# A change to a kernel

A Trainium2 kernel in Tile. Each change is traced through the code before it is run; then its result is given, and at the end why.

## The inputs

From the reference program:

~~~python
D_MODEL = 1024
BATCH = 1
SEQ = 256
DEPTH = 2
CHUNK = 64
N_A = DEPTH // 2
N_B = DEPTH - N_A
N_DENSE = (DEPTH + 1) // 2
N_MOE = DEPTH // 2
GMLP_CHUNK = 128
A_FFN = 6 * D_MODEL
A_HALF = A_FFN // 2
A_GROUPS = 8
A_GROUP_DIM = A_HALF // A_GROUPS
B_HEAD_DIM = 64
B_HEADS = D_MODEL // B_HEAD_DIM
Q_BLOCK = 128
D_FF = ((8 * D_MODEL // 3 + 255) // 256) * 256
N_EXPERTS = 8
TOP_K = 2
D_EXPERT = 7 * D_MODEL // 2
RMS_EPS = 1e-6
NEG_INF = -1e30
DEPTH_2 = 1
MIX_WIDTH = D_MODEL
ATT_HEADS = 8
ATT_HEAD_DIM = 64
ATT_W = ATT_HEADS * ATT_HEAD_DIM
ROPE_DIM = ATT_HEAD_DIM // 4
ROPE_THETA = 500000.0
MOBA_BLOCK = 256
MOBA_TOPK = 3
Q_BLOCK_2 = 64
MLSTM_HEADS = 4
MLSTM_QK_DIM = 64
MLSTM_V_DIM = 128
ML_QK_W = MLSTM_HEADS * MLSTM_QK_DIM
ML_V_W = MLSTM_HEADS * MLSTM_V_DIM
MLSTM_CHUNK = 64
D_FF_2 = 4 * D_MODEL
EPS = 1e-6
IN_SPLITS = (ATT_W, ATT_W, ATT_W, ML_QK_W, ML_QK_W, ML_V_W, ML_V_W, MLSTM_HEADS, MLSTM_HEADS)
_drawn_inputs = setup_inputs
def setup_inputs(seed=0):
    out = dict(first_inputs(seed))
    for name, value in second_inputs(seed + 1).items():
        if name != "x":
            out[name + "_2"] = value
    return out
def setup_inputs(seed=0):
    import zlib
    import numpy as np
    out = dict(_drawn_inputs(seed))
    spreads = {}
    factors = {'kv_norm_g': 8.0,
     'kv_b_f': 2.775,
     'k_norm_g': 2.831,
     'b_norm_g': 3.402,
     'q_norm_g': 8.0,
     'b_igate_2': 64.0,
     'g_mlstm_out_2': 66.917,
     'g_mix_post_2': 54.525,
     'g_mlp_pre_2': 55.826,
     'g_mlp_post_2': 84.64,
     'm_norm_g': 4.067}
    for name, (base, spread) in spreads.items():
        noise = np.random.default_rng([zlib.crc32(name.encode()), seed]).standard_normal(out[name].shape)
        drawn = base * np.exp(spread * noise) if base else spread * noise
        out[name] = __import__('jax').numpy.asarray(drawn.astype(out[name].dtype))
    for name, factor in factors.items():
        out[name] = (out[name] * factor).astype(out[name].dtype)
    return out
~~~

## The kernel

This version passes the check below. Parts that the changes do not touch are left out, as marked.

~~~python
import math
from contextlib import ExitStack
from fractions import Fraction
import numpy as np
import concourse.bass as bass
import concourse.tile as tile
from concourse import mybir
from concourse._compat import with_exitstack
F32 = mybir.dt.float32
F32R = mybir.dt.float32r
I32 = mybir.dt.int32
AF = mybir.ActivationFunctionType
OP = mybir.AluOpType
AX = mybir.AxisListType
D = 1024
KD = D // 128
NT = 2
# ... lines 18 to 23 left out
CAP = 96
# ... lines 25 to 32 left out
):
    nc = tc.nc
    ACT, DVE, PE, POOL = nc.scalar, nc.vector, nc.tensor, nc.gpsimd
    const = ctx.enter_context(tc.tile_pool(name="const", bufs=1))
    small = ctx.enter_context(tc.tile_pool(name="small", bufs=4))
    comm = ctx.enter_context(tc.tile_pool(name="comm", bufs=2))
    wp = ctx.enter_context(tc.tile_pool(name="wp", bufs=3))
# ... lines 40 to 42 left out
    def pi():
        return ps_i.tile([128, 512], F32, name="pi")
    def pt():
        return ps_t.tile([128, 512], F32, name="pt")
    def po():
        return ps_o.tile([128, 512], F32, name="po")
# ... lines 49 to 51 left out
    h = [const.tile([128, D], F32, name=f"h{t}") for t in range(NT)]
    def load_h(t):
        nc.sync.dma_start(h[t], x[0, t * 128:(t + 1) * 128, :])
    g_a = comm.tile([128, D], F32, name="gb")
# ... lines 56 to 61 left out
    first = small.tile([128, 1], F32, name="first", bufs=1)
    ACT.activation(first, ident[:, 0:1], AF.Square)
    POOL.affine_select(ident, ident, pattern=[[1, 128]], compare_op=OP.is_equal, fill=0.0,
                       base=0, channel_multiplier=-1)
    tri = const.tile([128, 128], F32, name="tri")
    POOL.memset(tri, 1.0)
    POOL.affine_select(tri, tri, pattern=[[1, 128]], compare_op=OP.is_ge, fill=0.0,
                       base=0, channel_multiplier=-1)
# ... lines 70 to 73 left out
    POOL.affine_select(maskb, maskb, pattern=[[-1, 128]], compare_op=OP.is_ge,
                       fill=NEG, base=0, channel_multiplier=1)
# ... lines 76 to 85 left out
    def rsqrt(ss, n, inv_d, out=None):
        v = small.tile([128, 32], F32, name="rs_v", bufs=2)[:, :n]
        w = small.tile([128, 32], F32, name="rs_w", bufs=2)[:, :n]
        i = small.tile([128, 32], I32, name="rs_i", bufs=2)[:, :n]
        t = small.tile([128, 32], F32, name="rs_t", bufs=2)[:, :n]
        y = small.tile([128, 32], F32, name="rs_y")[:, :n] if out is None else out
# ... lines 92 to 94 left out
        DVE.tensor_scalar(i, v.bitcast(I32), 1, None, op0=OP.logical_shift_right)
# ... lines 96 to 105 left out
        DVE.scalar_tensor_tensor(y, t, 2.38924456, y, op0=OP.add, op1=OP.mult)
        vyy(v)
        DVE.scalar_tensor_tensor(t, t, -10.0 / 3.0, t, op0=OP.add, op1=OP.mult)
        DVE.scalar_tensor_tensor(y, t, 5.0, y, op0=OP.add, op1=OP.mult)
        return y
    def log_sigmoid(dst, src, shape):
        def tmp(nm):
            return small.tile([128, 32], F32, name=nm, bufs=1)[:, :shape]
        a, e, s, s2, p = tmp("ls_a"), tmp("ls_e"), tmp("ls_s"), tmp("ls_s2"), tmp("ls_p")
        DVE.scalar_tensor_tensor(a, src, -1.0, src, op0=OP.mult, op1=OP.max)
        ACT.activation(e, a, AF.Exp, scale=-1.0)
        DVE.tensor_scalar(s, e, 2.0, None, op0=OP.add)
# ... lines 118 to 125 left out
        DVE.tensor_scalar(a, src, 0.0, None, op0=OP.min)
        DVE.tensor_sub(dst, a, p)
    class Unit:
        def __init__(self, K, N, pieces, kk=None, lazy=False, pool=None, spare=None):
            self.K, self.N, self.pieces, self.pool = K, N, pieces, pool
            self.raws, self.parts, self.done, self.k, self.at, self.ring = [], [], 0, 0, 0, []
            self.kk = 1024 // N if pool is not None or spare is not None else kk or 2048 // N
            while self.k < K and spare != []:
                self.load(spare.pop(0) if spare else None)
            if not lazy:
                self.split()
        def load(self, spare=None):
            N, k0 = self.N, self.k
            k1 = self.k = min(self.K, k0 + self.kk)
            if self.pool is not None:
                raw = comm.tile([128, 1024], F32, name="xn")
            elif spare is not None:
                sp, tag, bufs = spare
                raw = sp.tile([128, 1024], F32, name=tag, bufs=bufs)
            else:
                raw = wp.tile([128, 2048], F32, name="raw", bufs=raw_bufs)
            view = raw[:, :(k1 - k0) * N].rearrange("p (k n) -> p k n", n=N)
            for n0, n1, src in self.pieces:
                queue = nc.sync if self.pool is None else POOL
                queue.dma_start(view[:, :, n0:n1],
                                src[128 * k0:128 * k1, :].rearrange("(k p) n -> p k n", p=128))
            self.raws.append((raw, (k1 - k0) * N))
            self.ring.append(self.pool is None and spare is None)
        def split(self, one=1.0, after=0, sub=DVE):
# ... lines 155 to 160 left out
            for raw, w in self.raws[self.done:]:
                view = raw[:, :w].rearrange("p (k n) -> p k n", n=self.N)
                nk = w // self.N
                for k0 in range(0, nk, ks):
                    k1 = min(nk, k0 + ks)
                    if self.pool is not None:
                        hi = self.pool.tile([128, 1024], F32R, name="yhi", bufs=1)
# ... lines 168 to 171 left out
                    m = (k1 - k0) * self.N
                    hi, lo = (a[:, :m].rearrange("p (k n) -> p k n", n=self.N) for a in (hi, lo))
                    split(hi, lo, view[:, k0:k1], sub, one if len(self.parts) >= after else 1.0)
                    self.parts += [(hi[:, k], lo[:, k]) for k in range(k1 - k0)]
# ... lines 176 to 198 left out
    def proj(ps, xT, unit, K=KD):
        hi, lo = xT
        for k in range(K):
            PE.matmul(ps, hi[:, k, :], unit.hi(k), start=(k == 0), stop=False)
            PE.matmul(ps, hi[:, k, :], unit.lo(k), start=False, stop=False)
            PE.matmul(ps, lo[:, k, :], unit.hi(k), start=False, stop=(k == K - 1))
    def outproj(o, zT, unit, K, first, last, u0=0, mid=None):
        hi, lo = zT
        for ns in ((0,), (1,)) if last else ((0, 1),):
            if ns == (1,) and mid is not None:
                mid()
            for k in range(K):
                st, sp = first and k == 0, last and k == K - 1
                for n in ns:
                    c = slice(n * 512, n * 512 + 512)
                    PE.matmul(o[n], hi[:, k, :], unit.hi(u0 + k)[:, c], start=st, stop=False)
# ... lines 215 to 218 left out
    def transpose_split(hi, lo, src, K):
        for k0 in range(0, K, 4):
            kn = min(4, K - k0)
            p = pt().rearrange("p (k n) -> p k n", k=4)
            for k in range(kn):
                PE.transpose(p[:, k, :], src[:, (k0 + k) * 128:(k0 + k + 1) * 128], ident)
            split(hi[:, k0:k0 + kn, :], lo[:, k0:k0 + kn, :], p[:, :kn, :])
    def transpose_steps(hi, lo, src, K, bank):
        p, n = [], src.shape[0]
        def step(k):
            if k == 0:
                p.append(bank().rearrange("p (k n) -> p k n", k=4))
# ... lines 231 to 234 left out
    def run(steps):
        for f in steps:
            f()
    def gain(src_row, eng=None):
        g = comm.tile([128, D], F32, name="gb")
        bcast_row(g, src_row, eng)
        return g
    def ones_after(x):
        one = small.tile([128, 1], F32, name="one_after", bufs=2)
        DVE.tensor_scalar(one, x, 0.0, 1.0, op0=OP.mult, op1=OP.add)
        return one
    rstd = [None, None]
    def scaled(t, g, o=None, f=None):
        hg = comm.tile([128, D], F32, name="xn")
# ... lines 249 to 256 left out
    def scaled_T(hg):
        hi = comm.tile([128, KD, 128], F32R, name="xThi")
        lo = comm.tile([128, KD, 128], F32R, name="xTlo")
        transpose_split(hi, lo, hg, KD)
        return hi, lo
    def row_rstd(t, scr=None, both=False):
        if t == 0:
            rstd[0] = small.tile([128, NT], F32, name="rstd", bufs=3)
            rstd[1] = small.tile([128, NT], F32, name="rsum", bufs=2)
        scr = comm.tile([128, D], F32, name="xn") if scr is None else scr
        ts = slice(t, t + 1)
        ACT.activation(scr, h[t], AF.Square, accum_out=rstd[1][:, ts])
        if both:
            ts = slice(0, NT)
        if not both or t == NT - 1:
            rsqrt(rstd[1][:, ts], ts.stop - ts.start, 1.0 / D, rstd[0][:, ts])
    def rs(t):
        return rstd[0][:, t:t + 1]
    def prep(t, g, o=None, f=None, both=False):
        xT = scaled_T(scaled(t, g, o, f))
        row_rstd(t, both=both)
# ... lines 278 to 281 left out
    with tc.tile_pool(name="pa", bufs=2) as pa:
        load_h(1)
        units = [Unit(KD, 512, [(0, 512, a_w_in[0][:, A_HALF:A_HALF + 512])], kk=2, lazy=True)]
        xT = [prep(t, g_a, both=True) for t in range(NT)]
# ... lines 286 to 298 left out
        ssv = small.tile([128, 8, 8], F32, name="rk_gt", bufs=1)[:, 0:NT, 0:6]
        for c in range(6):
            un = units[0] if c == 0 else Unit(
                KD, 512, [(0, 512, a_w_in[0][:, A_HALF + 512 * c:A_HALF + 512 * c + 512])], kk=2 if c == 1 else None)
            for t in range(NT):
                p = pi()
# ... lines 305 to 310 left out
            if c == 1:
                g_f = gain(f_norm_g[0])
                p = pt()
# ... lines 314 to 317 left out
        ssum = small.tile([128, NT], F32, name="ssum")
        DVE.reduce_sum(ssum, ssv, axis=AX.X)
        rv = rsqrt(ssum, NT, 1.0 / A_HALF)
        o = [[po(), po()] for _ in range(NT)]
        prev = None
        def a_unit(g):
            return Unit(3, D, [(0, D, a_w_out[0][384 * g:384 * g + 384, :])])
        for g in range(8):
            c = slice(384 * g, 384 * g + 384)
            un = Unit(KD, 384, [(0, 384, a_w_in[0][:, c])], kk=4)
# ... lines 328 to 330 left out
            for t in range(NT):
                p = pi()
# ... lines 333 to 336 left out
            for t in range(NT):
# ... lines 338 to 341 left out
                p = pt()[:, :384]
# ... lines 343 to 365 left out
    def rotary(pool):
# ... lines 367 to 386 left out
        for _ in range(6):
            sc = Fraction(2) ** (11 - math.floor(math.log2(float(left))))
            part = Fraction(math.floor(left * sc)) / sc
            chunks.append(float(part))
            left -= part
        for part in reversed(chunks):
            for a in (alo, ahi.bitcast(F32)):
                DVE.tensor_scalar(pr, a, part, None, op0=OP.mult)
# ... lines 395 to 398 left out
        ACT.activation(sin[:, :, 0, :], acc, AF.Sin, scale=2.0 * math.pi)
        DVE.scalar_tensor_tensor(acc, acc, -1.0, acc, op0=OP.mult, op1=OP.max)
        DVE.tensor_scalar(acc, acc, -1.0, 0.25, op0=OP.mult, op1=OP.add)
        ACT.activation(cos[:, :, 0, :], acc, AF.Sin, scale=2.0 * math.pi)
    with tc.tile_pool(name="pf", bufs=2) as pf:
        g_b = gain(b_norm_g[0])
        o = [[po(), po()] for _ in range(NT)]
        prev = None
        NJ = D_FF // 256
        def f_unit(j):
            return Unit(2, D, [(0, D, f_w_out[0][256 * j:256 * j + 256, :])])
        for j in range(NJ):
            un = Unit(KD, 512, [(0, 256, f_w_in[0][:, 256 * j:256 * j + 256]),
                                (256, 512, f_w_in[0][:, D_FF + 256 * j:D_FF + 256 * j + 256])])
            zs = []
            for t in range(NT):
                p = pi()
# ... lines 416 to 440 left out
    def av_T(dst, p, ncol):
        q = pt()
# ... lines 443 to 457 left out
    def key_rows(pool, name, w, both):
        wa, wb = w[:, 0], w[:, 1]
        p = pt()[:, :256]
        PE.matmul(p, wa[:, 0, :], tri_ones, start=True, stop=False)
        if both:
# ... lines 463 to 469 left out
    def add_row(dst, r, rows, first):
        PE.matmul(dst, pair[:, r:r + 1].to_broadcast([128, 128]), rows, start=first, stop=True)
    def attention(pool, half, qT, kT, vv, o_dst, cum=None, lg_bufs=6):
        sums = [pool.tile([128, 8], F32, name="rs", bufs=4) for _ in range(NT)]
        ps, lgs, pTs, acc = {}, {}, {}, {}
# ... lines 475 to 478 left out
        def products(b, i):
            keys = 128 * (b + 1)
            for s in range(2):
                ps[b, i + s] = po()
            hs = [range(8)[heads(b, i + s)] for s in range(2)]
            for j in range(512 // keys):
                for s in range(2):
                    hh = hs[s][j]
                    pr = slice(64 * s, 64 * s + 64)
                    PE.matmul(ps[b, i + s][:, j * keys:(j + 1) * keys], qT[pr, hh // 2, 128 * b:128 * b + 128],
                              kT[pr, hh // 2, 0:keys], start=True, stop=cum is None)
                for s in range(2):
                    if cum is not None:
                        add_row(ps[b, i + s][:, j * keys:(j + 1) * keys], 8 * half + hs[s][j],
                                cum[0][:, 0:keys], False)
        def scores(b, i):
# ... lines 495 to 498 left out
            p = ps[b, i]
# ... lines 500 to 502 left out
            mx = small.tile([128, 4], F32, name="mx")[:, :nh]
            nm = small.tile([128, 4], F32, name="nm")[:, :nh]
            DVE.reduce_max(mx, p.rearrange("p (j k) -> p j k", j=nh), axis=AX.X)
# ... lines 506 to 518 left out
        def values(b, i):
            pT = pTs[b, i]
            if b not in acc:
                acc[b] = pi()
# ... lines 523 to 532 left out
    def head_T(dst, src, t, scale):
        n = src.shape[-1] // 128
        p = pt().rearrange("p (k n) -> p k n", k=4)[:, :n, :]
# ... lines 536 to 565 left out
    wr = const.tile([128, KD, 8], F32, name="wr")
    POOL.dma_start(wr, m_w_router[0].rearrange("(k p) e -> p k e", p=128))
    before = const.tile([128, 8, 8], F32, name="before")
    POOL.memset(before, 1.0)
    POOL.affine_select(before, before, pattern=[[1, 8], [-1, 8]], compare_op=OP.is_ge, fill=0.0,
                       base=-1, channel_multiplier=0)
    L = const.tile([128, NT, 8], F32, name="L")
    sel = const.tile([128, NT, 8], F32R, name="sel")
    sel1 = const.tile([128, NT, 8], F32, name="sel1")
    mgs = []
    def route(t, xf):
        for k0 in range(0, KD, 4):
            p = pt().rearrange("p (k n) -> p k n", k=4)
            for k in range(4):
                PE.transpose(p[:, k, :], mgs[t][:, (k0 + k) * 128:(k0 + k + 1) * 128], ident)
            if k0 == 0:
                ACT.activation(xf[:, k0:k0 + 4, :], p, AF.Copy)
            else:
                DVE.tensor_copy(xf[:, k0:k0 + 4, :], p)
        p = pt()[:, :8]
        for k in range(KD):
            PE.matmul(p, xf[:, k, :], wr[:, k, :], start=(k == 0), stop=(k == KD - 1))
        Lt = L[:, t, :]
        DVE.tensor_copy(Lt, p)
        gt, eq = (small.tile([128, 8, 8], F32, name=nm, bufs=1) for nm in ("rk_gt", "rk_eq"))
        rank = small.tile([128, 8], F32, name="rank", bufs=1)
        other, own = Lt[:, None, :].to_broadcast([128, 8, 8]), Lt[:, :, None].to_broadcast([128, 8, 8])
        DVE.tensor_tensor(eq, other, own, op=OP.is_equal)
        DVE.tensor_tensor(gt, other, own, op=OP.is_gt)
        DVE.tensor_mul(eq, eq, before)
        DVE.tensor_add(gt, gt, eq)
        DVE.reduce_sum(rank, gt, axis=AX.X)
        DVE.tensor_scalar(sel[:, t, :], rank, 1.5, None, op0=OP.is_le)
        DVE.tensor_scalar(sel1[:, t, :], rank, 0.5, None, op0=OP.is_le)
        return ones_after(rank[:, 0:1])
    ahead_of_moe = ExitStack()
    wx = ahead_of_moe.enter_context(tc.tile_pool(name="wx", bufs=2))
    with tc.tile_pool(name="pb", bufs=2) as pb:
# ... lines 604 to 607 left out
        def project(un, xT, f, N=512, then=None):
            for t in range(NT):
                p = pi()[:, :N]
# ... lines 611 to 614 left out
        gate = [pb.tile([128, D], F32, name=f"gate{t}", bufs=1) for t in range(NT)]
        for c in range(2):
            project(Unit(KD, 512, [(0, 512, b_w_in[0][:, D + 512 * c:D + 512 * c + 512])]), xT,
                    lambda t, p: ACT.activation(gate[t][:, 512 * c:512 * c + 512], p, AF.Sigmoid, scale=rs(t)))
        def head_norm(dst, nh=8, forget=False):
            c0, w = 16 * forget, 64 * nh
            def f(t, p):
# ... lines 622 to 627 left out
                ss = small.tile([128, 8], F32, name="ssh")[:, :nh]
                DVE.reduce_sum(ss, sq.rearrange("p (j k) -> p j k", j=nh), axis=AX.X)
# ... lines 630 to 634 left out
        def q_unit(c):
            return Unit(KD, 512, [(0, 512, b_w_in[0][:, 512 * c:512 * c + 512])])
        def k_unit(h0, h1):
            if h0 == 0:
                return Unit(KD, 16 + 64 * h1, [(0, 16, kv_w[:, 2 * D:2 * D + 16]),
                                               (16, 16 + 64 * h1, kv_w[:, 0:64 * h1])], kk=4)
            return Unit(KD, 64 * (h1 - h0), [(0, 64 * (h1 - h0), kv_w[:, 64 * h0:64 * h1])], kk=4)
        def v_unit(c):
            return Unit(KD, 512, [(0, 512, kv_w[:, D + 512 * c:D + 512 * c + 512])])
# ... lines 644 to 660 left out
        un, nxt = nxt, k_unit(4, 10)
        project(un, xT, head_norm(ks[0], 4, True), 272, q_T(0))
        lf = pb.tile([128, NT, 16], F32, name="lf", bufs=1)
        log_sigmoid(lf.rearrange("p a b -> p (a b)"), fx.rearrange("p a b -> p (a b)"), 32)
        cw = row_weights(pb, 5, lf)
        un, nxt = nxt, k_unit(10, 16)
        project(un, xT, head_norm(ks[1], 6), 384, q_T(1))
        un, nxt = nxt, v_unit(0)
        project(un, xT, head_norm(ks[2], 6), 384, k_T(0, 0, 4))
        cq = pb.tile([128, NT, 16], F32, name="cq", bufs=1)
        p = pt()[:, :32].rearrange("p (t n) -> p t n", t=2)
        PE.matmul(p[:, 0, :], tri, lf[:, 0, :], start=True, stop=True)
        PE.matmul(p[:, 1, :], ones, lf[:, 0, :], start=True, stop=False)
        PE.matmul(p[:, 1, :], tri, lf[:, 1, :], start=False, stop=True)
        DVE.tensor_copy(cq, p)
        crows = key_rows(pb, "crows", cw, False)
        vvs = [[], []]
        def val(c):
            def f(t, p):
                vt = pb.tile([128, 512], F32, name="vt", bufs=4)
                ACT.activation(vt, p, AF.Copy, scale=rs(t))
                vvs[c].append(vt)
            return f
        def o_dst(c):
            def f(b, acc, rc):
                tmp = pb.tile([128, 512], F32, name="qk", bufs=4)
                DVE.tensor_mul(tmp.rearrange("p (j k) -> p j k", j=8), acc, rc)
                gs = gate[b][:, 512 * c:512 * c + 512]
                DVE.tensor_mul(gs, gs, tmp)
            return f
        cum = (crows, cq)
        att = [attention(pb, c, qT[c], kT[:, 4 * c:4 * c + 4], vvs[c], o_dst(c), cum, 5) for c in range(2)]
        un, nxt = nxt, v_unit(1)
        project(un, xT, val(0), then=k_T(1, 4, 10))
        for a in att[0]:
            a[0]()
        project(nxt, xT, val(1), then=k_T(2, 10, 16))
        for a0, a1 in zip(att[0], att[1]):
            a0[1]()
            a1[0]()
            a0[2]()
        def wo_unit(c):
            return Unit(4, D, [(0, D, b_w_out[0][512 * c:512 * c + 512, :])])
        o = [[po(), po()] for _ in range(NT)]
        def end_b(t):
            hg = scaled(t, g_m, o[t])
            mgs.append(hg)
        out_project([gate[t][:, 0:512] for t in range(NT)], wo_unit(0),
                    [gate[t][:, 512:1024] for t in range(NT)], wo_unit(1), o, att[1], end_b,
                    lambda: route(0, comm.tile([128, KD, 128], F32, name="gb")))
    if stop == "B":
        return finish()
    with tc.tile_pool(name="pm", bufs=2) as pm:
        iota = pm.tile([128, 4 * CAP], F32, name="iota", bufs=1)[:, :3 * CAP]
        POOL.iota(iota, pattern=[[1, 3 * CAP]], base=0, channel_multiplier=0, allow_small_or_imprecise_dtypes=True)
        stri = pm.tile([128, 128], F32R, name="stri", bufs=1)
        DVE.tensor_sub(stri, tri, ident)
        def t28(nm):
            return pm.tile([128, NT, 8], F32, name=nm, bufs=1)
        def t2(nm):
# ... lines 721 to 747 stand in the diff
            DVE.reduce_max(m1, L, axis=AX.X)
            DVE.tensor_sub(sel2, sel.bitcast(F32), sel1)
            DVE.tensor_mul(x2, sel2, L)
            DVE.reduce_sum(m2, x2, axis=AX.X)
            e2, w1, w2 = t2("e2"), t2("w1"), t2("w2")
            DVE.tensor_sub(e2, m2, m1)
            DVE.tensor_mul(e2, e2, rstd[0])
            ACT.activation(e2, e2, AF.Exp)
            DVE.tensor_scalar(w1, e2, 1.0, None, op0=OP.add)
            DVE.reciprocal(w1, w1)
            DVE.tensor_mul(w2, w1, e2)
            gates = t28("gates")
            DVE.tensor_mul(sel1, sel1, b28(w1))
            DVE.tensor_mul(sel2, sel2, b28(w2))
            DVE.tensor_add(gates, sel1, sel2)
            return cnti, gates
        def col(a, t, e):
# ... lines 765 to 771 stand in the diff
            for i in range(ne):
                xgh = pm.tile([128, KD, 128], F32R, name="xgh", bufs=3)
                xgl = pm.tile([128, KD, 128], F32R, name="xgl", bufs=3)
                for a in (xgh, xgl):
# ... lines 776 to 803 stand in the diff
            for t in range(NT):
                PE.transpose(q[:CAP, 128 * t:128 * t + 128], oh[:, t, :].bitcast(F32), ident)
            ohT = pm.tile([128, 256], F32R, name="ohT", bufs=2)[:CAP]
            if gate is None:
                DVE.tensor_copy(ohT, q[:CAP, :256])
                return ohT
            for t in range(NT):
                PE.matmul(q[:CAP, 256:257], oh[:, t, :].bitcast(F32), gate(t), start=(t == 0), stop=(t == NT - 1))
            gg = small.tile([128, 4], F32, name="nm")[:CAP, 0:1]
            DVE.tensor_copy(ohT, q[:CAP, :256])
            DVE.tensor_copy(gg, q[:CAP, 256:257])
            return ohT, gg
        def w_in_of(e):
            if isinstance(e, int):
                return m_w_in[0, e]
            return m_w_in[0].rearrange("e d n -> (e d) n")[bass.ds(e * D, D), :]
        def w_out_of(e, c):
            if isinstance(e, int):
                return m_w_out[0, e, 512 * c:512 * c + 512, :]
            return m_w_out[0].rearrange("e d n -> (e d) n")[bass.ds(e * D_EXP + 512 * c, 512), :]
        def unit_in(e, c, s, **kw):
            c0 = D_EXP * s + 512 * c
            return Unit(KD, 512, [(0, 512, w_in_of(e)[:, c0:c0 + 512])], **kw)
        def unit_out(e, c, **kw):
            return Unit(4, D, [(0, D, w_out_of(e, c))], **kw)
        zTs = []
        for i in range(2):
            zTs.append([pm.tile([128, 4, 128], F32R, name=f"{nm}{i}", bufs=1) for nm in ("zh", "zl")])
            for a in zTs[i]:
                POOL.memset(a[:, :, CAP:].bitcast(F32), 0.0)
        def y_tiles():
            yh = pm.tile([128, D], F32R, name="yhi", bufs=1)
            yl = pm.tile([128, D], F32R, name="ylo", bufs=1)
            return yh[:CAP], yl[:CAP]
        def more_of(e, gates, base):
            res, steps = gather([e], base)
            run(steps)
            xgT, oh, rg = res[0]
            ohT = back(oh)
            oo = [po(), po()]
            for c in range(7):
                ps = []
                for s in range(2):
                    un = unit_in(e, c, s, pool=pm)
                    ps.append(pi())
                    proj(ps[s], xgT, un)
                    ps[s] = ps[s][:CAP]
                z = pm.tile([128, 512], F32, name="z")[:CAP]
                ACT.activation(z, ps[0], AF.Silu, scale=rg)
                DVE.scalar_tensor_tensor(z, ps[1], rg, z, op0=OP.mult, op1=OP.mult)
                zh, zl = zTs[c % 2]
                run(transpose_steps(zh[:, :, :CAP], zl[:, :, :CAP], z, 4, pt))
                outproj(oo, (zh, zl), unit_out(e, c, pool=pm), 4, c == 0, c == 6)
            yh, yl = y_tiles()
            for n in range(2):
                cs = slice(512 * n, 512 * n + 512)
                split(yh[:, cs], yl[:, cs], oo[n][:CAP])
            for n in range(2):
                for t in range(NT):
                    cs = slice(512 * n, 512 * n + 512)
                    p = pt()
                    PE.matmul(p, ohT[:, 128 * t:128 * t + 128], yh[:, cs], start=True, stop=False)
                    PE.matmul(p, ohT[:, 128 * t:128 * t + 128], yl[:, cs], start=False, stop=True)
                    DVE.scalar_tensor_tensor(h[t][:, cs], p, col(gates, t, e), h[t][:, cs],
                                             op0=OP.mult, op1=OP.add)
        W = w_in_2[0]
        hu = {}
        def ahead():
            hu[0] = Unit(KD, 256, [(0, 256, W[:, 2560:2816])], lazy=True, spare=[])
            hu[1] = Unit(KD, 264, [(0, 264, W[:, 2816:3080])], lazy=True, spare=[])
            hu[2] = Unit(KD, 512, [(0, 512, W[:, 1536:2048])], lazy=True, spare=[])
# ... lines 875 to 881 stand in the diff
            for i, ch in enumerate(chunks):
                order += [("a", i), ("b", i)] + ([("o", i - 1)] if i else [])
            order.append(("o", len(chunks) - 1))
            units, loads = [], []
            for kind, i in order:
                key = chunks[i] + ({"a": (0,), "b": (1,), "o": ()}[kind])
                if key in early:
                    un = early[key]
                else:
                    un = (unit_out if kind == "o" else unit_in)(*key, lazy=True, spare=[])
                un.kk = 2048 // un.N
                loads += [un] * -(-(un.K - un.k) // un.kk)
                units.append(un)
            in_ring = [sum(sum(un.ring) for un in units)]
            loads += ahead()
            pairs = [un for un in units for _ in range(4)]
            at = [0]
            def load_more():
                while loads and in_ring[0] < raw_bufs:
                    loads.pop(0).load()
                    in_ring[0] += 1
            def split_next():
                if at[0] < len(pairs):
                    un = pairs[at[0]]
                    if un.split_piece(held if 2 <= at[0] < 8 else 1.0):
                        in_ring[0] -= 1
                        load_more()
                    at[0] += 1
            load_more()
            for _ in range(split_bufs):
                split_next()
            state, gt, acc = {}, {}, []
            steps, res = [], []
            def in_pair(p, xgT, un, q):
                hi, lo = xgT
                for k in (2 * q, 2 * q + 1):
                    PE.matmul(p, hi[:, k, :], un.hi(k), start=(k == 0), stop=False)
                    PE.matmul(p, hi[:, k, :], un.lo(k), start=False, stop=False)
                    PE.matmul(p, lo[:, k, :], un.hi(k), start=False, stop=(k == KD - 1))
            def out_mms(oo, zT, un, k, c, ns):
                hi, lo = zT
                mms = []
                for n in ns:
                    cs = slice(n * 512, n * 512 + 512)
                    mms.append((oo[n], hi[:, k, :], un.hi(k)[:, cs], c == 0 and k == 0, False))
                    mms.append((oo[n], hi[:, k, :], un.lo(k)[:, cs], False, False))
                for n in ns:
                    cs = slice(n * 512, n * 512 + 512)
                    mms.append((oo[n], lo[:, k, :], un.hi(k)[:, cs], False, c == 6 and k == 3))
                return mms
            def y_split(e, n):
                yh, yl = state["y"]
                gg = state["back", e][1]
                cs = slice(512 * n, 512 * n + 512)
                ACT.activation(yh[:, cs], state["oo"][n][:CAP], AF.Copy, scale=gg)
                DVE.scalar_tensor_tensor(yl[:, cs], state["oo"][n][:CAP], gg, yh[:, cs].bitcast(F32),
                                         op0=OP.mult, op1=OP.subtract)
            def y_back(e, n):
                yh, yl = state["y"]
                ohT = state["back", e][0]
                cs = slice(512 * n, 512 * n + 512)
                for t in range(NT):
                    for y in (yh, yl):
                        PE.matmul(acc[NT * n + t], ohT[:, 128 * t:128 * t + 128], y[:, cs],
                                  start=(e == 0 and y is yh), stop=(e == 7 and y is yl))
            for (kind, i), un in zip(order, units):
                e, c = chunks[i]
                if kind != "o":
                    xgT, oh, rg = got[e]
                    bank = pi()
                    p = bank[:CAP]
                    for q in range(4):
                        in_pair(bank, xgT, un, q)
                        if kind == "a" and q == 3:
                            z = state["z"] = pm.tile([128, 512], F32, name="z")[:CAP]
                            ACT.activation(z, p, AF.Silu, scale=rg)
                        if kind == "b" and q == 3:
                            z = state["z"]
                            DVE.scalar_tensor_tensor(z, p, rg, z, op0=OP.mult, op1=OP.mult)
                        if i == 1 and kind == "a" and q == 1:
                            run(tr)
                            gt["cnti"], gt["gates"] = weights()
                        split_next()
                    if kind == "a" and c == 1 and e > 0:
                        for n in range(2):
                            if not acc:
                                acc += [po() for _ in range(4)]
                            y_back(e - 1, n)
                    if kind == "b":
                        zh, zl = state["zT", i] = zTs[i % 2]
                        tr = transpose_steps(zh[:, :, :CAP], zl[:, :, :CAP], z, 4, pi)
                    continue
                nxt = chunks[i + 1] if i + 1 < len(chunks) else None
                final = nxt is None
                if c == 0:
                    state["oo"] = [pt(), pt()]
                oo, zT = state["oo"], state.pop(("zT", i))
                if nxt is not None:
                    n_e, n_c = nxt
                    where = {}
# ... lines 982 to 992 stand in the diff
                    where[11] = lambda tr=tr: run(tr)
                    m = 0
                    for k in range(4):
                        for o_, st_, mv, a, z_ in out_mms(oo, zT, un, k, c, (0, 1)):
                            PE.matmul(o_, st_, mv, start=a, stop=z_)
                            m += 1
# ... lines 999 to 1005 stand in the diff
                        for n in range(2):
                            y_split(e, n)
                else:
                    state["y"] = y_tiles()
                    for n in range(2):
                        for k in range(4):
                            for o_, st_, mv, a, z_ in out_mms(oo, zT, un, k, c, (n,)):
                                PE.matmul(o_, st_, mv, start=a, stop=z_)
                            if n == k:
                                hu[0].split_piece()
                        if n == 1:
                            over = nc.values_load(gt["cnti"][0:1, 0:1], min_val=0, max_val=256)
                        y_split(e, n)
                    for n in range(2):
                        y_back(e, n)
                        for t in range(NT):
                            cs = slice(512 * n, 512 * n + 512)
                            DVE.tensor_add(h[t][:, cs], acc[NT * n + t], h[t][:, cs])
            return over, gt["gates"]
# ... lines 1025 to 1038 stand in the diff
                    more_of(e, gates, base)
        xT = [prep(t, g_pre) for t in range(NT)]
    ahead_of_moe.close()
    if stop == "M":
        return finish()
    def post(t, o, g, pool, tag, bufs):
        tmp, ss = [], small.tile([128, 2], F32, name="ss2")
        for n in range(2):
            scr = pool.tile([128, 512], F32, name=tag, bufs=bufs)
            ACT.activation(scr, o[n], AF.Square, accum_out=ss[:, n:n + 1])
            tmp.append(pool.tile([128, 512], F32, name=tag, bufs=bufs))
            DVE.tensor_mul(tmp[n], o[n], g[:, 512 * n:512 * n + 512])
        s1 = small.tile([128, 1], F32, name="ss")
        DVE.tensor_add(s1, ss[:, 0:1], ss[:, 1:2])
        r = rsqrt(s1, 1, 1.0 / D)
        def add(n):
            c = slice(n * 512, n * 512 + 512)
            DVE.scalar_tensor_tensor(h[t][:, c], tmp[n], r, h[t][:, c], op0=OP.mult, op1=OP.add)
        return add
    with tc.tile_pool(name="ph", bufs=2) as ph:
        def one(shape, nm, dt=F32):
            return ph.tile(shape, dt, name=nm, bufs=1)
        gml = one([128, 512], "gml")
        bcast_row(gml, g_mlstm_out_2[0:1, :])
        bif = one([128, 8], "bif")
        bcast_row(bif[:, 0:4], b_igate_2[0:1, :])
        bcast_row(bif[:, 4:8], b_fgate_2[0:1, :])
        mqT, mkT = one([128, 2, 256], "mqT"), one([128, 2, 256], "mkT")
        qT, kT = one([128, 4, 256], "qT"), one([128, 4, 256], "kT")
        g_up = gain(g_mlp_pre_2[0:1, :])
        def sec_of(c0, c1, f, un=None):
            un = un.split() if un else Unit(KD, c1 - c0, [(0, c1 - c0, W[:, c0:c1])])
            for t in range(NT):
                p = pi()[:, :c1 - c0]
                proj(p, xT[t], un)
                f(t, p)
        def keep(dst, name):
            def f(t, p):
                s = ph.tile([128, 512], F32, name=name)
                ACT.activation(s, p, AF.Copy, scale=rs(t))
                dst.append(s)
            return f
        mo = [one([128, 512], f"mo{t}") for t in range(NT)]
        gif = one([128, NT, 8], "gif")
        def o_gate(t, p):
            w = 256 if p.shape[-1] == 264 else 0
            ACT.activation(mo[t][:, w:w + 256], p[:, :256], AF.Sigmoid, scale=rs(t))
            if w:
                DVE.scalar_tensor_tensor(gif[:, t, :], p[:, 256:], rs(t), bif, op0=OP.mult, op1=OP.add)
                DVE.tensor_mul(mo[t], mo[t], gml)
        sec_of(2560, 2816, o_gate, hu[0])
        sec_of(2816, 3080, o_gate, hu[1])
        ms = []
        sec_of(1536, 2048, keep(ms, "sb"), hu[2])
        lfm = one([128, NT, 4], "lfm")
        fpre = one([128, NT, 4], "fpre")
        DVE.tensor_copy(fpre, gif[:, :, 4:8])
        log_sigmoid(lfm.rearrange("p a b -> p (a b)"), fpre.rearrange("p a b -> p (a b)"), 8)
        gw = row_weights(ph, 6, lfm, gif[:, :, 0:4])
        mv = []
        sec_of(2048, 2560, keep(mv, "mv"))
        for t in range(NT):
            q = pt().rearrange("p (k n) -> p k n", k=4)
            for k in range(4):
                PE.transpose(q[:, k, :], ms[t][:, 128 * k:128 * k + 128], ident)
            ts = slice(128 * t, 128 * t + 128)
            ACT.activation(mqT[:, :, ts], q[:, 0:2, :], AF.Copy)
            DVE.tensor_copy(mkT[:, :, ts], q[:, 2:4, :])
        Bt = one([128, NT, 4], "Bt")
        p = pt()[:, :8].rearrange("p (t n) -> p t n", t=2)
# ... lines 1109 to 1136 left out
        def m_scores(b, hs):
            keys = 128 * (b + 1)
            nh = 512 // keys
            pg = po()
            pq = {hh % 2: po() for hh in range(4)[hs]}
# ... lines 1142 to 1145 left out
            for c, hh in zip(cols, range(4)[hs]):
# ... lines 1147 to 1150 left out
            for c, hh in zip(cols, range(4)[hs]):
# ... lines 1152 to 1154 left out
            DVE.reduce_max(mx, pg.rearrange("p (j k) -> p j k", j=nh), axis=AX.X)
            DVE.tensor_scalar(mx, mx, 0.0, None, op0=OP.max)
            nmx = small.tile([128, 4], F32, name="mx")[:, :nh]
# ... lines 1158 to 1171 left out
        mixed = [one([128, D], f"mixed{t}") for t in range(NT)]
# ... lines 1173 to 1176 left out
        DVE.tensor_tensor(rden, rden, enm, op=OP.max)
        DVE.reciprocal(rden, rden)
        accm = {}
        def m_values(b, hs):
            sT = ph.tile([128, 512], F32, name="pT")
            av_T(sT, Es[b, hs.start], 512)
            if b not in accm:
                accm[b] = pi()
# ... lines 1185 to 1189 left out
            if hs.start == b:
                ss = small.tile([128, 4], F32, name="ssh")
# ... lines 1192 to 1197 left out
                f = small.tile([128, 4], F32, name="hf")
# ... lines 1199 to 1210 left out
        o = [[po(), po()] for _ in range(NT)]
        def wo2(c):
            return Unit(4, D, [(0, D, w_out_2[0][512 * c:512 * c + 512, :])])
        hgs = []
        def end_h(t):
            hgs.append(scaled(t, g_up, f=post(t, o[t], g_post, ph, "lg", 6)))
            row_rstd(t, mixed[t], True)
# ... lines 1218 to 1221 left out
        held = ones_after(xT[1][1][:, KD - 1, 127:128].bitcast(F32))
    if stop == "H":
        return finish()
    with tc.tile_pool(name="pu", bufs=2) as pu:
        g_post = gain(g_mlp_post_2[0:1, :])
        o = [[po(), po()] for _ in range(NT)]
        prev = None
        def u_unit(j):
            return Unit(4, D, [(0, D, w_down_2[0][512 * j:512 * j + 512, :])])
        for j in range(8):
            un = Unit(KD, 512, [(0, 512, w_up_2[0][:, 512 * j:512 * j + 512])], lazy=True)
            un.split(held if j == 1 else 1.0)
            zs = []
            for t in range(NT):
                p = pi()
# ... lines 1237 to 1264 left out
def kernel(**inputs):
# ... lines 1266 to 1274 left out
    out = nc.dram_tensor("out_0_dram", (1, 256, D), F32, kind="ExternalOutput").ap()
# ... lines 1276 to 1279 left out
~~~

## The check

Each version is built for the chip and then run in the instruction-level simulator with its race detector on. The run must end, and the outputs must be finite and agree with the reference within bounds. A version can fail by a data race, a semaphore race, a deadlock, NaN or inf, wrong values, a read of memory that it has not written, or a refusal by the build. The simulator fills memory that was never written with NaN and refuses most reads of bytes that still belong to an earlier tile. Tile gives a tile its slot at its first write; tiles of one tag take their slots in the order in which the code first writes them, while other ready work may be reordered; a deadlock over slots is found when the kernel is built.

## Change 1, to the kernel above

~~~diff
--- before.py
+++ after.py
@@ -721,27 +721,34 @@
             return pm.tile([128, NT], F32, name=nm, bufs=1)
         def b28(a):
             return a[:, :, None].to_broadcast([128, NT, 8])
-        held = route(1, pm.tile([128, KD, 128], F32, name="yhi", bufs=1))
         pos = small.tile([128, 8, 8], F32, name="rk_eq", bufs=1)[:, 0:NT, :]
-        p = pt()[:, :24].rearrange("p (t n) -> p t n", t=3)
         ones_r = tri1[:, 128:256]
-        PE.matmul(p[:, 0, :], stri, sel[:, 0, :], start=True, stop=True)
-        PE.matmul(p[:, 1, :], ones_r, sel[:, 0, :], start=True, stop=False)
-        PE.matmul(p[:, 1, :], stri, sel[:, 1, :], start=False, stop=True)
-        PE.matmul(p[:, 2, :], ones_r, sel[:, 0, :], start=True, stop=False)
-        PE.matmul(p[:, 2, :], ones_r, sel[:, 1, :], start=False, stop=True)
-        DVE.tensor_copy(pos, p[:, 0:2, :])
         xn = []
-        for t in range(NT):
+        def tile_0():
+            p = pt()[:, :8]
+            PE.matmul(p, stri, sel[:, 0, :], start=True, stop=True)
+            DVE.tensor_copy(pos[:, 0, :], p)
+            rows_of(0)
+        def rows_of(t):
             nh_ = comm.tile([128, D], F32R, name="xThi")
             nl_ = comm.tile([128, D], F32R, name="xTlo")
             split(nh_, nl_, mgs[t])
             xn.append((nh_, nl_))
-        for t in range(NT):
-            row_rstd(t, pm.tile([128, D], F32, name="yhi", bufs=1), both=True)
+        def tile_1():
+            p = pt()[:, :16].rearrange("p (t n) -> p t n", t=2)
+            PE.matmul(p[:, 0, :], ones_r, sel[:, 0, :], start=True, stop=False)
+            PE.matmul(p[:, 0, :], stri, sel[:, 1, :], start=False, stop=True)
+            DVE.tensor_copy(pos[:, 1, :], p[:, 0, :])
+            PE.matmul(p[:, 1, :], ones_r, sel[:, 0, :], start=True, stop=False)
+            PE.matmul(p[:, 1, :], ones_r, sel[:, 1, :], start=False, stop=True)
+            DVE.tensor_copy(counts, p[:, 1, :])
+            rows_of(1)
+            for t in range(NT):
+                row_rstd(t, pm.tile([128, D], F32, name="yhi", bufs=1), both=True)
+        counts = pm.tile([128, 8], F32, name="counts", bufs=1)
         def weights():
             cnt = pm.tile([128, 1], F32, name="cnt", bufs=1)
-            DVE.reduce_max(cnt, p[:, 2, :], axis=AX.X)
+            DVE.reduce_max(cnt, counts, axis=AX.X)
             cnti = pm.tile([128, 1], I32, name="cnti", bufs=1)
             DVE.tensor_copy(cnti, cnt)
             m1, m2, sel2, x2 = t2("m1"), t2("m2"), t28("sel2"), t28("x2")
@@ -765,7 +772,7 @@
             if isinstance(e, int):
                 return a[:, t, e:e + 1]
             return a[:, t, bass.ds(e, 1)]
-        def gather(es, base, bank=pt):
+        def gather(es, base, bank=pt, halves=False):
             ne = len(es)
             oh = pm.tile([128, NT, 2, CAP], F32R, name="oh")
             xg = []
@@ -776,28 +783,45 @@
                     POOL.memset(a[:, :, CAP:].bitcast(F32), 0.0)
                 xg.append((xgh, xgl))
             rg = small.tile([128, 4], F32, name="mx")
-            def hot():
-                for t in range(NT):
+            def hot(ts=range(NT)):
+                for t in ts:
                     for i, e in enumerate(es):
                         DVE.tensor_scalar(oh[:, t, i, :], iota[:, base:base + CAP], col(pos, t, e),
                                           col(sel.bitcast(F32), t, e), op0=OP.is_equal, op1=OP.mult)
-            def group(k0):
-                p = bank()[:, :4 * CAP].rearrange("p (k i n) -> p k i n", k=2, i=2)
+            ps = {}
+            def part(k0, t):
+                if t == 0:
+                    ps[k0] = bank()[:, :4 * CAP].rearrange("p (k i n) -> p k i n", k=2, i=2)
                 for k in range(2):
                     c = slice(128 * (k0 + k), 128 * (k0 + k) + 128)
-                    for t in range(NT):
-                        for s in range(2):
-                            PE.matmul(p[:, k, :ne, :], xn[t][s][:, c], oh[:, t, :ne, :],
-                                      start=(t == 0 and s == 0), stop=(t == 1 and s == 1))
+                    for s in range(2):
+                        PE.matmul(ps[k0][:, k, :ne, :], xn[t][s][:, c], oh[:, t, :ne, :],
+                                  start=(t == 0 and s == 0 and k == 0), stop=(t == 1 and s == 1),
+                                  skip_group_check=True)
+            def group(k0, ts=range(NT)):
+                for t in ts:
+                    part(k0, t)
+                p = ps[k0]
                 for i in range(ne):
                     split(xg[i][0][:, k0:k0 + 2, :CAP], xg[i][1][:, k0:k0 + 2, :CAP], p[:, :, i, :])
-            def factors():
+            def factors(bank=bank):
                 q = bank()
                 for i in range(ne):
                     for t in range(NT):
                         PE.matmul(q[:CAP, i:i + 1], oh[:, t, i, :].bitcast(F32), rs(t), start=(t == 0), stop=(t == NT - 1))
                 DVE.tensor_copy(rg[:CAP, :ne], q[:CAP, :ne])
             res = [(xg[i], oh[:, :, i, :], rg[:CAP, i:i + 1]) for i in range(ne)]
+            if halves:
+                def head():
+                    hot((0,))
+                    for k0 in range(0, KD, 2):
+                        part(k0, 0)
+                def tail():
+                    hot((1,))
+                    for k0 in range(0, KD, 2):
+                        group(k0, (1,))
+                    factors(pt)
+                return res, [head, tail]
             return res, [hot] + [(lambda k0=k0: group(k0)) for k0 in range(0, KD, 2)] + [factors]
         def back(oh, bank=pt, gate=None):
             q = bank()
@@ -875,7 +899,7 @@
             for u, kk in zip(range(3), (8, 4, 4)):
                 hu[u].kk = kk
             return [hu[u] for u in range(3) for _ in range(8 // hu[u].kk)]
-        def experts(early, first):
+        def experts(early, first, held):
             got = dict(enumerate(first))
             chunks = [(e, c) for e in range(8) for c in range(7)]
             order = []
@@ -982,11 +1006,11 @@
                     if n_c == 1:
                         gate = lambda t, e=n_e: gt["gates"][:, t, e:e + 1]
                         where[5] = lambda e=n_e: state.__setitem__(("back", e), back(got[e][1], pi, gate))
-                    if n_e % 2 == 1 and n_e < 7 and n_c in (2, 3):
+                    if n_e % 2 == 0 and n_c in (2, 3):
                         if n_c == 2:
-                            r, st = gather([n_e + 1, n_e + 2], 0, pi)
-                            steps = st
-                            got[n_e + 1], got[n_e + 2] = r
+                            es = [q for q in (n_e + 1, n_e + 2) if q < 8]
+                            r, steps = gather(es, 0, pi)
+                            got.update(zip(es, r))
                             where[3] = steps[0]
                         else:
                             where[5] = steps[5]
@@ -999,7 +1023,7 @@
                             if m in where:
                                 where[m]()
                         split_next()
-                    if n_e % 2 == 1 and n_e < 7 and n_c >= 3:
+                    if n_e % 2 == 0 and n_c >= 3:
                         steps[n_c - 2]()
                     if c == 6:
                         state["y"] = y_tiles()
@@ -1025,14 +1049,18 @@
         early = {(0, c, s): unit_in(0, c, s, lazy=True) for c, s in ((0, 0), (0, 1), (1, 0))}
         xg, y = [(pm, "xgh", 3), (pm, "xgl", 3)], [(pm, "ylo", 1), (pm, "yhi", 1)]
         gbs, xns, wxs = [(comm, "gb", 2)] * 2, [(comm, "xn", 2)] * 2, [(wx, "st", 2)] * 2
-        for e, c, spare in ((0, 4, xg + y), (1, 4, wxs + gbs), (2, 3, xns + [(pm, "st", 1)])):
-            early[e, c, 0] = unit_in(e, c, 0, lazy=True, spare=spare)
+        for e, c, s, spare in ((0, 2, 1, xg + y), (1, 4, 0, wxs + gbs), (2, 3, 0, xns + [(pm, "st", 1)])):
+            early[e, c, s] = unit_in(e, c, s, lazy=True, spare=spare)
         g_pre = gain(g_mix_pre_2[0:1, :])
         g_post = gain(g_mix_post_2[0:1, :])
-        first, steps = gather([0, 1], 0)
-        run(steps)
+        tile_0()
+        first, steps = gather([0], 0, po, True)
+        steps[0]()
+        held = route(1, pm.tile([128, KD, 128], F32, name="yhi", bufs=1))
+        tile_1()
+        steps[1]()
         with tc.manual_schedule(engines={mybir.EngineType.PE, mybir.EngineType.Activation, mybir.EngineType.DVE}):
-            over, gates = experts(early, first)
+            over, gates = experts(early, first, held)
         with tc.If(over > CAP, preferred_fallthrough_block=False):
             for base in (CAP, 2 * CAP):
                 with tc.For_i(0, 8, 1) as e:
~~~

### Trace

1. The hunks in order.
 - Hunk 1 (721): removes the early `held = route(1, ...)`, splits the position matmuls into `tile_0` and `tile_1`, adds `counts` (128x8, pool pm), and moves the two `row_rstd` calls, with tag `yhi` scratch, into `tile_1`. Among the tags touched: `yhi`, `xThi`, `xTlo`, and `pt` banks.
 - Hunk 2 (765): `gather` gains `halves`.
 - Hunk 3 (776): `hot` takes tile indices; `part` and `group` split the accumulation by token tile; one start flag per bank; `factors(bank)`; `head` and `tail`.
 - Hunk 4 (875): `experts` takes `held`.
 - Hunk 5 (982): later gathers come at even `n_e`, with one or two experts.
 - Hunk 6 (999): the step guard follows the same parity.
 - Hunk 7 (1025): the spare unit (0,4,0) becomes (0,2,1). After the early loads come `tile_0`, a gather of expert 0 in `po` banks, `route(1)` with a `yhi` tile, `tile_1`, the tail, and then `experts`.

2. Positions and counts. `tile_0` computes `stri` times `sel[:, 0, :]` into an 8-column view and copies it to `pos[:, 0, :]`. `sel[:, 0, :]` comes from `route(0, ...)`, passed to `out_project` in the pb block. `tile_1` forms `ones_r*sel0 + stri*sel1`, copies it to `pos[:, 1, :]`, and then opens a second group at columns 8 to 15 of the same bank. Does that second `start=True` harm the first result? The Trainium skill's PSUM page says such a start clears written bits and not data, and the first group is already finished, so its values stand. `counts` is written by `DVE.tensor_copy(counts, p[:, 1, :])` before `weights()` reads it. This closes.

3. The reuse of `pos`. It sits in tag `rk_eq` with bufs=1, and `route` also uses `rk_eq` for `eq`. The new order is: `pos` tile first written in `tile_0`, then `route(1)` asks for a fresh `rk_eq` tile, then `tile_1` writes `pos[:, 1, :]` and later gathers read `pos`. Formerly `route(1)` came before `pos`. Does `eq` in `route(1)` then have to wait for `pos`? The printed lines are `pos = small.tile([128, 8, 8], F32, name="rk_eq", bufs=1)[:, 0:NT, :]` and `gt, eq = (small.tile([128, 8, 8], F32, name=nm, bufs=1) for nm in ("rk_gt", "rk_eq"))`. Both come from pool `small` with one slot. `pos` takes the slot at `DVE.tensor_copy(pos[:, 0, :], p)`. It frees the slot only after its last accessor, which is a `hot` in a late gather, or in `more_of`. The first write of `eq` in `route(1)`, `DVE.tensor_tensor(eq, other, own, op=OP.is_equal)`, needs that slot.

4. Does this wait close into a cycle? `tile_1` writes `pos[:, 1, :]` from `sel[:, 1, :]`. `sel[:, 1, :]` comes from `rank`, which comes from `gt`, to which `eq` is added by `DVE.tensor_add(gt, gt, eq)`. So `eq` waits for the release of `pos`, the release of `pos` waits for `tile_1` and the gathers, and those wait for `eq`. The chain holds whatever order the scheduler picks, since first writes within one tag follow the code, `pos` before `eq`. This is a cycle over a slot.

5. The second single-slot tag, `yhi`. The list `y = [(pm, "ylo", 1), (pm, "yhi", 1)]` is a spare for unit (0,2,1). With N=512, `kk = 1024 // N` is 2, K is 8, and the `while` in `__init__` makes four loads: `xgh`, `xgl`, `ylo`, `yhi`. So a DMA writes the `yhi` slot before `tile_0` in code order. Next comes `held = route(1, pm.tile([128, KD, 128], F32, name="yhi", bufs=1))`, whose first `ACT.activation(xf[:, k0:k0 + 4, :], p, AF.Copy)` needs the same slot. The raw is lazy, and its key is looked up only in `experts`, by `if key in early`, and split there by `split_next`.

6. When would that raw be read? The order begins a0, b0, a1, b1, o0, a2, b2. Four splits go to each unit in `pairs`, so a2 and b2 need care: the units are numbered 0 to 6 with b2 at 6, giving splits 24 to 27. Splits 2 to 7 take `held`, the result of `route(1)`. The splitting also lies inside `manual_schedule`, after the call of `route(1)`. `split_piece` is among the lines left out, but the raw's contents cannot be consumed before its splits are issued there, and the pieces ahead of it need `held`. So `route(1)` waits for the raw, and the raw's consumption waits for `route(1)`. This is a second cycle. In the earlier code the route and both `row_rstd` tiles came before the early loads, so the tag was free.

7. `part` and its flags. For `k0=0`, t=0: k=0, s=0 starts and clears the bank's bits over all four quadrants. k=0, s=1 adds. k=1, s=0 has no start and finds clear bits in other columns, so it overwrites. t=1 then adds everywhere. That matches the PSUM page of the Trainium skill on sharing one start across disjoint columns. With ne=1 only `i=0` columns are written, and only `p[:, :, 0, :]` is read. Values close. Whether `skip_group_check` is accepted by the builder is not shown elsewhere in the printed lines.

8. Banks in `head`. Four `po` tiles stay open from `head` to `tail`. `o = [[po(), po()] for _ in range(NT)]` shows four are available at once, and `route(1)`, `tile_1` and `factors(pt)` use `pt` instead. No bank cycle appears there.

9. The gathers at even `n_e`: 0 gives experts 1 and 2, 2 gives 3 and 4, 4 gives 5 and 6, and 6 gives only 7. Every `got[e]` is filled once. `xgh` has three slots: the raw, expert 0, expert 1; expert 2 then needs the raw's slot. That gather is called at `o` with i=1, after b2 has been multiplied, so that wait would be met. The move to (0,2,1) resolves this tag, but not `yhi`.

10. The spare `xn` loads. Unit (2,3,0) takes two `comm` `xn` slots that held `mgs`. Their DMAs wait for `rows_of(0)` and `rows_of(1)`, one each, which come later in the code, and `route(1)` does not read those raws. This alone makes no cycle in the printed lines.

11. Weighing. The arithmetic, flags and expert indices hold. Two single-slot tags do not: `rk_eq`, where the `eq` of `route(1)` waits for a `pos` that itself needs `route(1)`, and `yhi`, where the `xf` of `route(1)` waits for a raw split only after `held`. In the order of the instructions `xf` is met first, at the ACT copy. Neither depends on timing, and such slot cycles are found while the kernel is built. The forecast is a deadlock.

Verdict before the run: it deadlocks (chance of passing: 3 in 100).

### Result

The version deadlocked.

~~~text
DeadlockException: Deadlock detected!
Tile xgh_5879 (needed by I-5881, InstMemset from kernel.py::783) is waiting for a slot of tag 'xgh' (without tag= or offset=, a tile's tag is its name) of pool 'pm' (bufs=3); all of that tag's slots are held by xgh_5320, xgh_5354, xgh_5875.
Tile xgl_5880 (needed by I-5882, InstMemset from kernel.py::783) is waiting for a slot of tag 'xgl' (without tag= or offset=, a tile's tag is its name) of pool 'pm' (bufs=3); all of that tag's slots are held by xgl_5322, xgl_5355, xgl_5876.
Tile yhi_5380 (needed by I-5386, InstActivation from kernel.py::582) is waiting for a slot of tag 'yhi' (without tag= or offset=, a tile's tag is its name) of pool 'pm' (bufs=1); all of that tag's slots are held by yhi_5326.
Tile gb_5342 (needed by I-5343, InstDMACopy from kernel.py::51) is waiting for a slot of tag 'gb' (without tag= or offset=, a tile's tag is its name) of pool 'comm' (bufs=2); all of that tag's slots are held by gb_5332, gb_5334.
Tile raw_5499 (needed by I-5500, InstDMACopy from kernel.py::150) is waiting for a slot of tag 'raw' (without tag= or offset=, a tile's tag is its name) of pool 'wp' (bufs=7); all of that tag's slots are held by raw_5310, raw_5312, raw_5314, raw_5316, raw_5318, raw_5479, raw_5489.
If the tiles on a line above must be live at the same time, raise bufs= for their tag or give some of them another tag.
  line 1304, in kernel: with tile.TileContext(nc) as tc:
~~~

## Trying a fix

Steps 5 and 6 found it: `yhi_5380`, the `xf` of `route(1)` (I-5386), waits for `yhi_5326`, the early raw of unit (0,2,1). The `xgh`, `xgl`, `gb` and `raw` lines are backed up behind it. Steps 3 and 4's `rk_eq` cycle would follow, so both tags need mending.

~~~diff
--- before.py
+++ after.py
@@ -722,5 +722,5 @@
         def b28(a):
             return a[:, :, None].to_broadcast([128, NT, 8])
-        pos = small.tile([128, 8, 8], F32, name="rk_eq", bufs=1)[:, 0:NT, :]
+        pos = small.tile([128, NT, 8], F32, name="ls_a", bufs=1)
         ones_r = tri1[:, 128:256]
         xn = []
@@ -1048,4 +1048,9 @@
             return over, gt["gates"]
         early = {(0, c, s): unit_in(0, c, s, lazy=True) for c, s in ((0, 0), (0, 1), (1, 0))}
+        tile_0()
+        first, steps = gather([0], 0, po, True)
+        steps[0]()
+        held = route(1, pm.tile([128, KD, 128], F32, name="yhi", bufs=1))
+        tile_1()
         xg, y = [(pm, "xgh", 3), (pm, "xgl", 3)], [(pm, "ylo", 1), (pm, "yhi", 1)]
         gbs, xns, wxs = [(comm, "gb", 2)] * 2, [(comm, "xn", 2)] * 2, [(wx, "st", 2)] * 2
@@ -1054,9 +1059,4 @@
         g_pre = gain(g_mix_pre_2[0:1, :])
         g_post = gain(g_mix_post_2[0:1, :])
-        tile_0()
-        first, steps = gather([0], 0, po, True)
-        steps[0]()
-        held = route(1, pm.tile([128, KD, 128], F32, name="yhi", bufs=1))
-        tile_1()
         steps[1]()
         with tc.manual_schedule(engines={mybir.EngineType.PE, mybir.EngineType.Activation, mybir.EngineType.DVE}):
~~~

The `xf` and both `row_rstd` scratches now take `yhi` before the spare raw, as in the passing kernel. `pos` sits in `ls_a`, idle until `log_sigmoid` in `ph`, and adds no space, so `eq` is free to write. The `gb` spares still precede `g_pre`. Expert 2's `xgh` slot waits only for the raw of (0,2,1), split before its gather. Left-out users of `ls_a` or a hidden PSUM fault remain the risk; a pass is likely. Chance of passing: 80 in 100.

The patched version passed the check.

The run confirms that both changes together let the build finish and the check pass; the patched version was not run on a chip. The patch cures the fault and keeps the split by token tile. It gives up the spare loads and gains standing ahead of `route(1)` in the code. `pos` could also take a tag of its own through `t28`, which needs one more slot in `pm`; that was not run. Neither the move nor the new tag of `pos` was tested alone.

## Why change 1 failed

The rule comes from the statement of the check: tiles of one tag are first written in code order, so a tile on a single slot needs every use of the tile before it to finish without its help. Before the change, `route` and both `row_rstd` calls stood ahead of the early loads, and `route(1)` ahead of `pos`, which protected `yhi` and `rk_eq` alike. The `rk_eq` cycle stands in the code; no run showed it alone.

On a chip. The build stops while the instructions are being ordered, so no program exists and nothing reaches a chip.

The trace in hindsight. Steps 5 and 6 decided it, and the message confirms their pair. Recounted, the four loads, unit 6 and splits 24 to 27 hold. Steps 3 and 4 found a cycle over `rk_eq` that the message does not list, as the ACT copy into `xf` blocks before `eq` is reached; the patched version no longer has it, because `pos` moves to `ls_a`. Step 9's slot count is borne out by the `xgh` line. Step 6 noted the left-out `split_piece`, but the printed call order carries the conclusion. The patched version settles the doubt of step 7 over `skip_group_check`, which it keeps and which the build accepts.

To carry over. When a change moves a call past eager loads that borrow other tags' slots, check for each of those tags, a single-slot one first, whether a slot is free or can be released without the moved call's help before the moved call's tile of that tag is first written. Do the same for scratch tags that the moved call shares with a tile still live around it.
